# A change to a kernel

A Trainium2 kernel in raw Bass. Each change is traced through the code before it is run; then its result is given, and at the end why.

## The inputs

From the reference program:

~~~python
D_MODEL = 2048
BATCH = 1
SEQ = 256
DEPTH = 2
N_MIXERS = 2
N_RET_LAYERS = (DEPTH + 1) // 2
N_GDN_LAYERS = DEPTH // 2
N_MEM = 256
MIX_WIDTH = 2 * D_MODEL
TOK_WIDTH = 3 * MIX_WIDTH // 4
MEM_WIDTH = MIX_WIDTH - TOK_WIDTH
QK_HEAD_DIM = 128
N_QK_HEADS = TOK_WIDTH // 256
QK_WIDTH = N_QK_HEADS * QK_HEAD_DIM
RET_V_HEAD_DIM = TOK_WIDTH // N_QK_HEADS
GDN_V_HEAD_DIM = 128
N_GDN_V_HEADS = TOK_WIDTH // GDN_V_HEAD_DIM
GDN_GQA = N_GDN_V_HEADS // N_QK_HEADS
MEM_HEADS = 4
MEM_HEAD_DIM = MEM_WIDTH // MEM_HEADS
CONV_WIDTH = 4
CHUNK = 64
ROPE_BASE = 10000.0
CONV_CH = 2 * QK_WIDTH + TOK_WIDTH
RET_COLS = CONV_CH + MEM_WIDTH + MIX_WIDTH
GDN_COLS = RET_COLS + 2 * N_GDN_V_HEADS
DEEPNORM_ALPHA = (2.0 * DEPTH) ** 0.25
DEEPNORM_BETA = (8.0 * DEPTH) ** -0.25
LN_EPS = 1e-5
NORM_EPS = 1e-6
DEPTH_2 = 1
MIX_WIDTH_2 = D_MODEL
POOL_WIDTH = MIX_WIDTH_2 // 2
POOL_WINDOWS = (2, 4, 8, 16)
POOL_GROUP = POOL_WIDTH // len(POOL_WINDOWS)
HGRN_HEAD_DIM = 128
def setup_inputs(seed=0):
    out = dict(first_inputs(seed))
    for name, value in second_inputs(seed + 1).items():
        if name != "x":
            out[name + "_2"] = value
    return out
def setup_inputs(seed=0):
    import zlib
    import numpy as np
    out = dict(_drawn_inputs(seed))
    spreads = {}
    factors = {'ret_norm_g': 8.0,
     'gdn_norm_g': 21.652,
     'pool_b_2': 5.017,
     'mem': 3.738,
     'w_mem_kv': 3.703}
    for name, (base, spread) in spreads.items():
        noise = np.random.default_rng([zlib.crc32(name.encode()), seed]).standard_normal(out[name].shape)
        drawn = base * np.exp(spread * noise) if base else spread * noise
        out[name] = jnp.asarray(drawn.astype(out[name].dtype))
    for name, factor in factors.items():
        out[name] = (out[name] * factor).astype(out[name].dtype)
    return out
~~~

## The kernel

This version passes the check below. Parts that the changes do not touch are left out, as marked.

~~~python
import math
from contextlib import ExitStack
import numpy as np
import concourse.bass as bass
from concourse import mybir
P = 128
SEQ, D = 256, 2048
TT = SEQ // P
MIX = 2 * D
TOK = 3 * MIX // 4
MEMW = MIX - TOK
QKW = TOK // 2
CONV = 2 * QKW + TOK
NVH = TOK // P
COL = 512
KB = 4
HALF = KB * COL // 2
# ... lines 18 to 22 left out
MSCALE = 256.0 ** -0.5
LN_EPS, EPS = 1e-5, 1e-6
FF = 4 * D
FFG = FF // COL
LEVELS = [2 ** i for i in range(7)]
WINDOWS = (2, 4, 8, 16)
TWO_PI = 2 * math.pi
TURN_PARTS = (6.28125, 1.9350051879882812e-03, 3.0199159819567e-07)
ROUND = 1.5 * 2 ** 23
PI_BELOW = 3.1415925
TINY = 2.0 ** -64
C_ID, C_TRI, C_SAME, C_OWN, C_LV = 0, P, 2 * P, 3 * P, 4 * P
SQ = 8
C_PAIR = C_OWN + P // SQ + SQ
C_FREQ = C_LV + 7 * P
C_MAIN = C_FREQ + 64
# ... lines 39 to 53 left out
        size, at = LEVELS[n], C_PAIR + pair_columns(n)
# ... lines 55 to 60 left out
        at = C_DEC + h * 2 * P
# ... lines 62 to 65 left out
        at = C_POOL + n * 3 * P
# ... lines 67 to 99 left out
def fill(phase, step, g=0):
    for bank in range(4):
        before = 0
        for name, rounds, steps in PHASES:
            if name == phase and step in steps[bank]:
                return bank, g * len(steps[bank]) + (before + steps[bank].index(step) + 1)
            before += rounds * len(steps[bank])
    raise KeyError((phase, step))
C_RG, C_GG, C_PB, C_PS, C_LB, C_HW, C_MP, C_LP, N_ROWS = 0, 24, 25, 33, 41, 57, 65, 81, 97
U_KV0 = 0
# ... lines 110 to 116 left out
U_MLP = U_P0 + 6
UNITS = U_MLP + 2 * FFG
# ... lines 119 to 126 left out
def build(nc, x_in, x_turned, mem_turned, columns, pos_in, w_ret, w_gdn, a_log, dt_bias, w_kv, w_out,
# ... lines 128 to 131 left out
    with ExitStack() as ctx:
# ... lines 133 to 136 left out
        def sem(name):
            return ctx.enter_context(nc.semaphore(name))
        raw = [sb(f"raw{j}", KB * COL) for j in range(4)]
        whi = [sb(f"whi{j}", HALF, f32r) for j in range(4)]
        wlo = [sb(f"wlo{j}", HALF, f32r) for j in range(4)]
        a_hi, a_lo = sb("a_hi", 16 * SEQ, f32r), sb("a_lo", 16 * SEQ, f32r)
        b_hi, b_lo = sb("b_hi", KB * SEQ, f32r), sb("b_lo", KB * SEQ, f32r)
        x_sb = sb("x_sb", TT * D)
        kv = sb("kv", 2 * 8 * SEQ)
        mk, mv, y_sb = kv[:, 0:8 * SEQ], kv[:, 8 * SEQ:], kv[:, :]
        cst = sb("cst", C_MAIN)
# ... lines 148 to 150 left out
        small = sb("small", 256)
        gates = sb("gates", 6 * TT * NVH)
        eps_sb, lb, pos_sb = sb("eps_sb", 2), sb("lb", 16), sb("pos_sb", TT, i32)
# ... lines 154 to 160 left out
        dn, dt_, lw, xi, ui, pi = (big[:, k * 1024:(k + 1) * 1024] for k in range(6))
# ... lines 162 to 171 left out
            return small[:, 130 + 2 * n:132 + 2 * n]
        weighted = big[:, 2048:6144]
        def level_mask(n):
            return cst[:, C_LV + n * P:C_LV + (n + 1) * P]
        accs = [psum(f"acc{p}") for p in range(2)]
        banks = [psum(f"bank{p}") for p in range(2)]
# ... lines 178 to 183 stand in the diff
        out_added = sem("out_added")
        filled = [sem(f"filled{b}") for b in range(4)]
        emptied = [sem(f"emptied{b}") for b in range(4)]
        a_hi_in, b_hi_in = sem("a_hi_in"), sem("b_hi_in")
        staged = [sem(f"staged{c}") for c in range(4)]
        signals = {
            "ab_hi": "high part of the gates' weights",
            "ab_lo": "low part of the gates' weights",
            "ab_loaded": "the gates' weights and parameters",
            "branch_ready": "a group's gated output",
# ... lines 194 to 200 stand in the diff
            "y_tile_scaled": "scaled columns of tile 0 of y",
# ... lines 202 to 207 stand in the diff
            "decay_ready": "a group's decays between tokens",
            "sums_stored": "log decays of the delta rule, tokens in columns, in DRAM",
            "rows_here": "a group's log decays on all partitions",
            "taps_ready": "a group's taps",
            "gated": "a tile's output times its gate",
# ... lines 213 to 231 left out
            "ln_stats": "variances of the rows",
            "ln_mean": "minus the means of the rows",
            "logf_ready": "logs of the forget gates",
            "merged": "the lower triangles' columns of both tiles for a level",
            "triangles": "a group's products of keys with their decays",
            "lower_ready": "a group's lower triangles and the inverses of their 8 x 8 squares",
            "squares_placed": "a group's 8 x 8 squares, row by row",
            "mneg": "minus the largest scores",
            "ones_made": "ones and epsilons",
            "out_ready": "a finished piece of the output",
            "pool_hi": "high part of a pooled group",
# ... lines 243 to 249 stand in the diff
            "rows_spread": "a row of gains or offsets on all partitions",
            "scale_ready": "a group's gains",
            "silu_done": "silu of k, of q, or of v",
# ... lines 253 to 258 stand in the diff
            "x_final": "a chunk of x after a norm or a block",
            "x_loaded": "x",
            "y_squared": "sums of squares of y's chunks",
            "y_summed": "and their sums",
        }
        s = {name: sem(name) for name in signals}
        def stage(c):
            return (n1, n0, cv, sq)[c]
        def staged_part(f):
            return stage(f // 2)[:, (f % 2) * COL:(f % 2 + 1) * COL]
        block = ctx.enter_context(nc.Block())
        @block.sync
        def _(sp):
            def load(m, j, first, second):
                if not (isinstance(m, int) and m == 0):
                    sp.wait_ge(lo_ready, 8 * m + 2 * j - 6)
                view = raw[j][:, :].rearrange("p (k c) -> p k c", k=KB)
                for dst, src in ((first[0](view), first[1]), (second[0](view), second[1])):
                    sp.dma_start(dst, src.rearrange("(k p) c -> p k c", p=P)).then_inc(raw_loaded[j], 16)
# ... lines 278 to 282 left out
            def wide_qk(m, w, g):
                for j in range(4):
                    rows = slice(COL * j, COL * (j + 1))
                    load(m, j,
                         (lambda v: v[:, :, 0:256], w[rows, ds(256 * g, 256)]),
                         (lambda v: v[:, :, 256:512], w[rows, ds(QKW + 256 * g, 256)]))
            def tall(m, w, row):
                for j in range(4):
                    for_cols = slice(COL * j, COL * (j + 1))
                    load(m, j,
# ... lines 293 to 307 stand in the diff
            def kv_units(m, layer):
                for c in range(4):
                    if m + c == 0:
                        first_unit(w_kv[0])
                        parameters()
                    else:
                        wide(m + c, w_kv[layer], COL * c)
            def layer(m, w, wo):
# ... lines 316 to 349 left out
            for t in range(TT):
                for c in range(4):
                    if t == 0 and c:
                        sp.wait_ge(s["tile_out"], c)
                    else:
                        sp.wait_ge(s["out_ready"], 2 + c if t else 1)
                    at = t * D + c * COL
                    sp.dma_start(out[0, t * P:(t + 1) * P, c * COL:(c + 1) * COL], x_sb[:, at:at + COL]).then_inc(s["stored"], 16)
            sp.wait_ge(s["stored"], 16 * 8)
        @block.gpsimd
        def _(pool):
            def add_first_tile():
                for c in range(1, 4):
                    at = slice(c * COL, (c + 1) * COL)
                    pool.wait_ge(s["y_tile_scaled"], c)
                    pool.tensor_tensor(x_sb[:, at], weighted[:, at], x_sb[:, at], ALU.add).then_inc(s["tile_out"], 1)
# ... lines 366 to 377 stand in the diff
        def _(pe):
            def loads(step):
                return lambda q: step(q // 2) if q % 2 else None
            def sub_of_new(m, j, pair, start, stop, between, rounded, split):
                for q in (2 * j, 2 * j + 1):
                    pe.wait_ge(hi_ready, 8 * m + q + 1)
                    rounded(q)
                    for w in (whi, wlo):
                        if w is wlo:
                            pe.wait_ge(lo_ready, 8 * m + q + 1)
                        for t in range(TT):
                            for k in range(2):
                                block = (q % 2) * 2 + k
                                at = (4 * j + block) * SEQ + t * P
                                pe.matmul(acc[pair][t][:, :], a_hi[:, at:at + P], w[q % 4][:, k * COL:(k + 1) * COL],
                                          start=start and w is whi and block == 0, stop=False)
                    split(q)
                    for t in range(TT):
                        for k in range(2):
                            block = (q % 2) * 2 + k
                            at = (4 * j + block) * SEQ + t * P
                            w_h = whi[q % 4][:, k * COL:(k + 1) * COL]
                            mm = pe.matmul(acc[pair][t][:, :], a_lo[:, at:at + P], w_h, start=False, stop=stop and block == KB - 1)
                    mm.then_inc(sub_used, 1)
                    if between:
                        between(q)
# ... lines 404 to 423 stand in the diff
                if not (isinstance(added, int) and added <= 0):
                    pe.wait_ge(out_added, 2 * added)
                for j in range(4):
                    sub_of_new(m, j, pair, j == 0, j == 3, between,
                               lambda f: pe.wait_ge(a_hi_in, 8 * count + f + 1), lambda f: (before_low(f), low_in(phase, f)))
            def sub(m, j, hi_t, lo_t, block0, pair, start, stop, between, early=False):
                for q in (2 * j, 2 * j + 1):
                    def product(t, k, a, w, first=False, last=False):
                        block = (q % 2) * 2 + k
                        at = (block0 + block) * SEQ + t * P
                        return pe.matmul(acc[pair][t][:, :], a[:, at:at + P], w[q % 4][:, k * COL:(k + 1) * COL],
                                         start=first and start and block == 0, stop=last and stop and block == KB - 1)
                    if early and q == 2 * j + 1:
                        pe.wait_ge(lo_ready, 8 * m + q + 1)
# ... lines 438 to 444 left out
                    else:
                        pe.wait_ge(hi_ready, 8 * m + q + 1)
# ... lines 447 to 450 left out
                        pe.wait_ge(lo_ready, 8 * m + q + 1)
# ... lines 452 to 454 left out
                    mm.then_inc(sub_used, 1)
# ... lines 456 to 467 left out
            def last_by_tiles(m, b, hi_t, lo_t, block0, pair):
                def products(t, j, ready, parts):
                    dst = acc[(pair + j) % 2][t][:, :]
                    for q in (2 * j, 2 * j + 1):
# ... lines 472 to 479 left out
                        if t == 1 and parts[-1][1] is wlo:
                            mm.then_inc(sub_used, 1)
# ... lines 482 to 732 left out
            def layer(m, w, b0, steps, phase, att, first_steps, placing, count, last_steps=None, spread_first=False):
# ... lines 734 to 824 left out
            def hgrn_level(g, n):
# ... lines 826 to 828 left out
                for hh in range(4):
                    c = slice(hh * P, (hh + 1) * P)
                    left = ks[:, hh * SEQ:hh * SEQ + P] if n == 7 else ks[:, c]
# ... lines 832 to 867 left out
            def pool_maps(g):
                in_place("pool", "da", g)
                in_place("pool", "db", g)
                for n, step in enumerate(("ya", "yb")):
                    dst, done = take("pool", step, g)
                    for c in range(2):
                        for k in range(2):
                            at = 4096 + ((2 * g + n) * 2 + k) * SEQ + c * P
                            mm = pe.matmul(dst[:, c * SEQ:(c + 1) * SEQ], big[:, at:at + P],
# ... lines 877 to 883 stand in the diff
                    pe.wait_ge(s["consts_loaded"], 16)
            kv_units(U_KV0, 0, 0, "mem0", 0, constants_in)
            layer(U_RET, W_RET, 0, ret_steps, "ret", "att0", None, "x0", 1)
            kv_units(U_KV1, W_KV1, 4 * B_L1, "mem1", 2, lambda c: turn_x("x1", x_sb, 1, c))
            def gate_steps(q):
# ... lines 889 to 944 left out
            with pe.Fori(0, (FFG - 2) // 2) as r:
                mlp(2 * r + 1, 1)
                mlp(2 * r + 2, 0)
            mlp(FFG - 1, 1)
            tall(UNITS - 1, B_MLP + FFG - 1, 0, W_MLP + FFG, ("mlp", FFG - 1), after_tall=True, held=0, tiled=True)
        @block.scalar
# ... lines 951 to 957 stand in the diff
                act.activation(whi[q % 4][:, :], raw[j][:, (q % 2) * HALF:(q % 2 + 1) * HALF], ACT.Copy).then_inc(hi_ready, 1)
            def hi(m, j):
                half(m, 2 * j)
                half(m, 2 * j + 1)
            def unit(m, between=None, first=0):
                for q in range(2 * first, 8):
                    half(m, q)
# ... lines 965 to 974 left out
            def wide_out(m, pair, func, dst, norm=None, taken=None):
                act.wait_ge(sub_used, 8 * m + 8)
                if taken is not None:
                    act.wait_ge(wide_taken, 2 * taken)
                for t in range(TT):
                    scale = 1.0 if norm is None else inverse_rms(norm)[:, t:t + 1]
                    act.activation(dst(t), acc[pair][t][:, :], func, scale=scale).then_inc(wide_taken, 1)
# ... lines 982 to 985 left out
            def full(phase, step, g=0):
                b, n = fill(phase, step, g)
                act.wait_ge(filled[b], n)
                return bank[b], emptied[b]
            def copy_out(phase, step, g, dst, src=lambda b: b[:, :], func=ACT.Copy, **kw):
                b, done = full(phase, step, g)
# ... lines 992 to 1004 stand in the diff
                act.activation(bank[b][:, :], staged_part(f), ACT.Copy).then_inc(filled[b], 1)
            def a_part(f, phase, freed, scale=None):
                if phase in STAGED:
                    return from_staged(f, phase, freed)
                if freed:
                    act.wait_ge(sub_used, freed)
                b, _ = full(phase, f"f{f}")
                for k in range(2) if scale is not None else [None]:
                    if k is None:
                        op = act.activation(a_hi[:, f * COL:(f + 1) * COL], b[:, :], ACT.Copy)
                    else:
                        at = f * COL + k * SEQ
                        op = act.activation(a_hi[:, at:at + SEQ], b[:, k * SEQ:(k + 1) * SEQ], ACT.Copy,
                                            scale=cols[:, scale + 2 * f + k:scale + 2 * f + k + 1])
                op.then_inc(a_hi_in, 1)
# ... lines 1020 to 1037 left out
            def b_parts(phase, g, used, scale=None, held=None):
                if used is not None:
                    act.wait_ge(sub_used, 8 * used)
                for n, step in enumerate(("ba", "bb")):
# ... lines 1042 to 1045 left out
                    else:
                        for k in range(2):
                            at = n * COL + k * SEQ
                            op = act.activation(b_hi[:, at:at + SEQ], b[:, k * SEQ:(k + 1) * SEQ], ACT.Copy,
                                                scale=scale(2 * n + k))
                    op.then_inc(b_hi_in, 1)
            def stage_load(c, src):
                act.dma_start(stage(c)[:, :], src[:, c * 1024:(c + 1) * 1024]).then_inc(staged[c], 16)
            def kv_slots(m, w, middle, x_phase, late=lambda: None, later=lambda: None, second=None):
                def v_out(c, n):
                    return lambda q: wide_out(m + n, n % 2, ACT.Copy, lambda t: mv[:, t * 1024 + c * COL:t * 1024 + (c + 1) * COL],
                                              taken=w + n) if q == 2 else None
                def last_k(q):
                    v_out(0, 2)(q)
                    if q in (4, 6):
                        chunk_parts((q - 4) // 2, x_phase, m + 3)
                unit(m + 1, second)
                middle()
                unit(m + 2)
                late()
                unit(m + 3, last_k)
                for q in range(4):
                    half(m + 4, q)
                    if q == 1:
                        later()
                    if q in (0, 2):
                        chunk_parts(2 + q // 2, x_phase, m + 3)
                v_out(1, 3)(2)
            def root(n, dst, src, count, scale):
                act.wait_ge(s["stats"], n)
                act.activation(small[:, dst:dst + count], src, ACT.Sqrt, scale=scale, bias=eps_sb[:, 1:2]).then_inc(s["root_ready"], 1)
            def head_roots(n):
                root(n, 226, small[:, 218:226], 8, 1.0 / P)
            def layer(m, w, b0, steps, phase, att, first_steps=None, after=None, last_steps=lambda q: None,
# ... lines 1080 to 1142 left out
                def weights(g):
                    if g:
                        act.wait_ge(s["att_p_turned"], n_att(att) + g)
                    for t in range(TT):
                        bk, done = full(att, f"s{t}", g)
                        act.wait_ge(s["mneg"], 2 * (n_att(att) + g) + t + 1)
                        for h in range(2):
                            c = 2 * t + h
                            op = act.activation(lw[:, c * SEQ:(c + 1) * SEQ], bk[:, h * SEQ:(h + 1) * SEQ], ACT.Exp,
                                                scale=MSCALE, bias=small[:, 110 + c:111 + c],
# ... lines 1153 to 1195 left out
            def ret_steps(g, n, at, pair):
# ... lines 1197 to 1201 left out
                if n == 18:
                    if not is_first(g):
                        b, c = fill("ret", "o1", g - 1)
                        act.wait_ge(filled[b], c)
# ... lines 1206 to 1210 left out
            def first_tap(dst, tile, step, g):
                b, n = fill("gdn", step, g)
                act.wait_ge(filled[b], n)
                for k in range(2):
                    c = slice(((tile + k) % 4) * SEQ, ((tile + k) % 4 + 1) * SEQ)
                    op = act.activation(dst[:, c], bank[b][:, k * SEQ:(k + 1) * SEQ], ACT.Copy,
                                        scale=small[:, 88 + tile + k:89 + tile + k])
# ... lines 1218 to 1236 left out
            def gdn_steps(g, n, at, pair):
# ... lines 1238 to 1244 left out
                if n == (11 if is_first(g) or isinstance(g, int) and g == 1 else 4):
                    if not is_first(g):
                        b, c = fill("gdn", "n64", g - 1)
                        act.wait_ge(filled[b], c)
# ... lines 1249 to 1256 left out
                    act.activation(dn[:, :], dn[:, :], ACT.Exp, scale=-1.0).then_inc(s["decay_ready"], 1)
                if n == 13:
                    act.wait_ge(s["taps_ready"], g + 1)
                    if not is_first(g):
                        b, c = fill("gdn", "qs", g - 1)
                        act.wait_ge(filled[b], c)
# ... lines 1263 to 1274 left out
                if n == 18:
                    b, c = fill("gdn", "ss", g)
                    act.wait_ge(filled[b], c)
                    act.activation(s_root, bank[b][:, 0:4], ACT.Sqrt, bias=eps_sb[:, 1:2]).then_inc(s["key_root"], 1)
                if n == 18:
                    if not is_first(g):
                        b, c = fill("gdn", "o1", g - 1)
                        act.wait_ge(filled[b], c)
# ... lines 1283 to 1299 left out
                if n in (31, 32):
# ... lines 1301 to 1303 left out
                    for hh in range(4):
                        to = t * COL + hh * P
                        op = act.activation(n1[:, to:to + P], b[:, hh * P:(hh + 1) * P], ACT.Copy,
                                            scale=s_val[:, 4 * t + hh:4 * t + hh + 1])
# ... lines 1308 to 1371 left out
                        for k in {1: (0, 1), 2: (2,)}.get(c, ()):
                            between(k)
                op.then_inc(s["y_squared"], 1)
                act.wait_ge(s["y_summed"], n // 2 + 1)
                rms_root(n)
# ... lines 1377 to 1383 stand in the diff
                               ACT.Sqrt, bias=eps_sb[:, 0:1]).then_inc(s["ln_root"], 1)
            def centre(n):
                if n == 0:
                    act.wait_ge(s["ln_mean"], 1)
                centred("norm0", n)
            def centred(phase, n):
                b, count = fill(phase, f"c{n}")
                act.wait_ge(emptied[b], count - 1)
                at = (n % 2) * D + n // 2 * COL
                act.activation(bank[b][:, :], x_sb[:, at:at + COL], ACT.Identity, bias=small[:, 164 + n % 2:165 + n % 2])\
                    .then_inc(filled[b], 1)
            def scaled_y(phase, n):
# ... lines 1396 to 1398 left out
                act.activation(bank[b][:, :], y_sb[:, at:at + COL], ACT.Copy, scale=inverse_rms(1)[:, n % 2:n % 2 + 1])\
                    .then_inc(filled[b], 1)
# ... lines 1401 to 1409 left out
            def gates_hi():
                act.wait_ge(s["ab_loaded"], 48)
                act.activation(b_hi[:, 0:16 * n48], n0[:, 0:16 * n48], ACT.Copy).then_inc(s["ab_hi"], 1)
            def chunk_mem(c):
                for f in (2 * c, 2 * c + 1):
# ... lines 1415 to 1442 stand in the diff
                ln_rows(0)
            layer(U_RET, W_RET, 0, ret_steps, "ret", "att0", None, after_ret,
                  lambda q: chunk_mem(0) if q == 6 else None)
            for q in range(4):
                half(U_KV1, q)
                if q in (0, 2):
                    chunk_mem(1 + q // 2)
            half(U_KV1, 4)
            chunk_mem(3)
            half(U_KV1, 5)
# ... lines 1453 to 1465 left out
            act.activation(zs[0:n48, 0:SEQ], b[0:n48, 0:SEQ], ACT.Copy).then_inc(emptied[fill("gates", "abt")[0]], 1)
            def gate_steps(q):
                if q == 4:
                    b, _ = full("gates", "ab")
                    ab = b[:, 0:2 * n48].rearrange("p (t c) -> p t c", t=TT)
                    act.activation(gate(2), ab[:, :, NVH:], ACT.Sigmoid).then_inc(s["gate_step"], 1)
                if q == 5:
                    act.wait_ge(s["gate_dve"], 1)
                    act.activation(n1[:, 160:208], n1[:, 112:160], ACT.Exp, scale=-1.0).then_inc(s["gate_step"], 1)
# ... lines 1475 to 1478 left out
            def gate_sums(q):
# ... lines 1480 to 1485 left out
                act.activation(sq[0:n48, 0:P], b[0:n48, 0:P], ACT.Copy).then_inc(done, 1)
                act.wait_ge(done, fill("gates", "turned")[1])
# ... lines 1488 to 1498 left out
            def hgrn_steps(g, q):
# ... lines 1500 to 1508 left out
                if q == 3 + g:
                    for n, step in enumerate(("fa", "fb")):
# ... lines 1511 to 1513 left out
                        act.activation(bank[to][:, :], b[:, :], ACT.Sigmoid, scale=-1.0).then_inc(filled[to], 1)
                        act.activation(b[:, :], b[:, :], ACT.Sigmoid).then_inc(s["forget_ready"], 1)
                if q == 5 + g:
                    for n, step in enumerate(("ga", "gb")):
                        to, c = fill("hgrn", step, g)
                        act.wait_ge(emptied[to], c - 1)
                        act.activation(bank[to][:, :], dn[:, n * COL:(n + 1) * COL], ACT.Ln).then_inc(filled[to], 1)
# ... lines 1521 to 1527 left out
                for n in range(8):
                    if q == (8 + 2 * n if n else 9):
# ... lines 1530 to 1536 left out
                        act.activation(banks[1][:, :], (sq, br)[n % 2][:, :], ACT.Exp).then_inc(s["lev_exp"], 1)
# ... lines 1538 to 1546 left out
            def pool_parts(g):
                act.wait_ge(s["pool_mapped"], g + 1)
                act.activation(a_hi[:, g * KB * SEQ:(g + 1) * KB * SEQ], (sq, br)[g][:, :], ACT.Copy).then_inc(s["pool_hi"], 1)
# ... lines 1550 to 1552 left out
            def in_o0(q):
# ... lines 1554 to 1556 left out
                if q == 6:
                    b, c = fill("hgrn", "o1", 1)
                    act.wait_ge(filled[b], c)
                    act.dma_start(big[:, 2048:2048 + 4 * 384], consts[:, C_POOL:C_POOL + 4 * 384]).then_inc(s["pool_loaded"], 16)
# ... lines 1561 to 1567 left out
            def in_o1(q):
                if q == 2:
                    wide_out(U_P0 + 2, 1, ACT.Copy, tiles(n1), 0)
                if q == 5:
                    b, c = fill("pool", "yb", 0)
                    act.wait_ge(filled[b], c)
# ... lines 1574 to 1586 left out
            def relu_out(g, pair):
                if not (isinstance(g, int) and g == 0):
                    b, n = fill("mlp", "bb", g - 1)
                    act.wait_ge(filled[b], n)
# ... lines 1591 to 1633 left out
        def _(dve):
            tt, ts, stt = dve.tensor_tensor, dve.tensor_scalar, dve.scalar_tensor_tensor
            MUL, ADD, SUB, MAX, MIN = ALU.mult, ALU.add, ALU.subtract, ALU.max, ALU.min
# ... lines 1637 to 1647 left out
            def a_part(f, phase, count, scale=None):
                b, done = full(phase, f"f{f}")
                dve.wait_ge(a_hi_in, 8 * count + f + 1)
                hi = a_hi[:, f * COL:(f + 1) * COL].bitcast(f32)
                lo = a_lo[:, f * COL:(f + 1) * COL]
                if scale is None:
                    op = tt(lo, b[:, :], hi, SUB)
                else:
                    for k in range(2):
                        c = slice(k * SEQ, (k + 1) * SEQ)
                        op = stt(out=lo[:, c], in0=b[:, c], scalar=cols[:, scale + 2 * f + k:scale + 2 * f + k + 1],
                                 in1=hi[:, c], op0=MUL, op1=SUB)
                op.then_inc(done, 1)
# ... lines 1661 to 1826 left out
            def conv(dst, g, begun, tiles, between=lambda tap: None):
                for tap in (2, 1, 0):
                    shift = 3 - tap
# ... lines 1830 to 1856 left out
            rows = by(inv[:, :], 8)
# ... lines 1858 to 1897 left out
            def gdn_base(g):
                b, done = full("gdn", "rep", g)
                low = b[:, :].rearrange("p (m j i) -> p m j i", j=SQ, i=SQ)
# ... lines 1901 to 2046 left out
            def gdn_layer_body(g, at, pair, first=False):
                def queries_and_keys(rows):
                    turn_out("gdn", g, accs[pair], rows, steps=("q", "k"))
                second = isinstance(g, int) and g == 1
# ... lines 2051 to 2061 left out
                dve.wait_ge(sub_used, 8 * at + 8)
# ... lines 2063 to 2096 left out
            def layer(m, w, b0, body, end, att, n_att, beside=lambda j: None):
# ... lines 2098 to 2152 left out
            def norm_by_pieces(i, phase, part):
                def rows(f):
# ... lines 2155 to 2159 left out
                def scaled(f):
                    for t, x in enumerate(rows(f)):
                        stt(out=x, in0=x, scalar=small[:, 162 + t:163 + t], in1=lnw[:, D + f * SEQ:D + (f + 1) * SEQ],
                            op0=MUL, op1=ADD).then_inc(s["x_final"], 1)
# ... lines 2164 to 2178 left out
            def first_layer_norm(after):
# ... lines 2180 to 2182 left out
                for c in range(4):
# ... lines 2184 to 2188 left out
                    for t, (b, _) in enumerate(centred):
                        tt(x_sb[:, t * D + c * COL:t * D + (c + 1) * COL], b[:, :], lnw[:, D + c * COL:D + (c + 1) * COL], ADD)\
# ... lines 2191 to 2193 left out
                    if c in after:
                        after[c]()
            def scale_x():
                return ts(x_sb[:, :], x_sb[:, :], ALPHA, None, MUL)
            def keys(m, w, c):
                dve.wait_ge(sub_used, 8 * (m + c) + 8)
# ... lines 2200 to 2217 stand in the diff
            ts(turns, whole, ROUND, None, SUB)
# ... lines 2219 to 2240 stand in the diff
                if j:
                    a_part(2 * j - 2, "mem1", 2)
                    a_part(2 * j - 1, "mem1", 2)
            layer(U_RET, W_RET, 0, ret_layer_body, ret_last, "att0", 0, mem_beside)
            a_part(6, "mem1", 2)
            a_part(7, "mem1", 2)
# ... lines 2247 to 2260 left out
            stt(out=xs, in0=xa, scalar=-1.0, in1=xa, op0=MUL, op1=MAX).then_inc(s["gate_dve"], 1)
# ... lines 2262 to 2264 left out
            tt(xa, xa, n1[:, 208:256], ADD).then_inc(done, 1)
# ... lines 2266 to 2296 left out
            def invert_tile(n, t):
                dve.wait_ge(s["y_squared"], n // 2 + t + 1)
                dve.tensor_reduce(small[:, 148 + t:149 + t], small[:, 140 + 4 * t:144 + 4 * t], AX.X, ADD).then_inc(s["y_summed"], 1)
                dve.wait_ge(s["rms_root"], n + t + 1)
                scale = dve.reciprocal(inverse_rms(n)[:, t:t + 1], small[:, 242 + 2 * n + t:243 + 2 * n + t])
                if t == 0:
                    scale.then_inc(s["tile_scaled"], 1)
                dve.drain()
            def add_weighted(n, c, t, done):
                at = slice(t * D + c * COL, t * D + (c + 1) * COL)
                stt(out=x_sb[:, at], in0=weighted[:, at], scalar=inverse_rms(n)[:, t:t + 1], in1=x_sb[:, at],
                    op0=MUL, op1=ADD).then_inc(done, 1)
# ... lines 2309 to 2318 left out
            def add_normalised(n, done, phase, part, w):
                dve.wait_ge(s["y_squared"], n // 2 + 1)
                dve.tensor_reduce(small[:, 148:150], by(small[:, 140:148], 2), AX.X, ADD).then_inc(s["y_summed"], 1)
                invert_rms(n).then_inc(s["y_scaled"], 1)
                dve.drain()
                def piece(f):
                    rows = [slice(t * D + f * SEQ, t * D + (f + 1) * SEQ) for t in range(TT)]
                    if f < 2:
                        for t, at in enumerate(rows):
                            stt(out=x_sb[:, at], in0=weighted[:, at], scalar=inverse_rms(n)[:, t:t + 1], in1=x_sb[:, at],
                                op0=MUL, op1=ADD).then_inc(done, 1)
# ... lines 2330 to 2337 left out
            def hgrn_gates(g):
# ... lines 2339 to 2343 left out
                for hh in range(4):
                    low_, rest = (lb[:, k + 4 * g + hh:k + 4 * g + hh + 1] for k in (0, 8))
# ... lines 2346 to 2348 left out
                for n, step in enumerate(("fa", "fb")):
                    b, done = full("hgrn", step, g)
                    ts(dn[:, n * COL:(n + 1) * COL], b[:, :], TINY, None, MAX).then_inc(done, 1)
# ... lines 2352 to 2368 left out
            def hgrn_arg(g, n):
                size = 2 ** n
                left, right = sides(pi, size)
# ... lines 2372 to 2374 left out
                tt(compact(buf[:, COL:], size), mid, left, SUB).then_inc(s["lev_arg"], 1)
            def hgrn_scale(g, n):
# ... lines 2377 to 2383 left out
                right, left = banks[1][:, 0:COL], banks[1][:, COL:]
                if n == 7:
                    tt(compact(qs, size), sides(cv, size)[1], compact(right, size), MUL)
                    tt(sides(ks, size)[0], sides(lw, size)[0], compact(left, size), MUL).then_inc(s["lev_ready"], 1)
                    return
                def part(buf, t, side):
                    return by(buf, 4)[:, :, t * P:(t + 1) * P].rearrange("p h (b two c) -> p h b two c", two=2, c=size)[:, :, :, side, :]
                def half(buf, t):
# ... lines 2392 to 2396 left out
                tt(half(qs, 1), part(lw[:, :], 1, 0), half(left, 1), MUL).then_inc(s["lev_ready"], 1)
# ... lines 2398 to 2499 left out
            m, rows = UNITS - 1, big[:, 0:D]
# ... lines 2501 to 2520 left out
def parameter_columns(inputs):
    rows = np.concatenate([np.ravel(inputs[n]) for n in (
# ... lines 2523 to 2545 left out
~~~

## The check

Each version is built for the chip and then run in the instruction-level simulator with its race detector on. The run must end, and the outputs must be finite and agree with the reference within bounds. A version can fail by a data race, a semaphore race, a deadlock, NaN or inf, wrong values, a read of memory that it has not written, or a refusal by the build. The simulator fills memory that was never written with NaN and refuses most reads of bytes that still belong to an earlier tile. The race detector takes semaphore waits and drains, with what follows from them, as order. Queue order serves between TensorE's matmuls and transposes, except in the row-tile case below; on another engine it does not order a compute instruction's write after an earlier compute instruction's read, whatever the distance. It also counts as data races, when nothing orders them, two engines on one PSUM bank and 32-partition quadrant, reads included; two matmuls from different row tiles of one tiling mode into one bank and quadrant; and two Pool instructions in which different Q7 cores both read or both write the same 16 partitions, the cores being counted from each operand's start partition. A wait on an engine's compute instruction covers its earlier compute instructions. Most reads of SBUF or PSUM bytes last written under another tensor's name are refused, padding included.

## Change 1, to the kernel above

~~~diff
--- before.py
+++ after.py
@@ -178,6 +178,8 @@
         acc = [[accs[p][:, t * COL:(t + 1) * COL] for t in range(TT)] for p in range(2)]
         bank = [banks[b // 2][:, (b % 2) * COL:(b % 2 + 1) * COL] for b in range(4)]
         raw_loaded = [sem(f"raw_loaded{j}") for j in range(4)]
+        first_halves = [sem(f"first_half{j}") for j in range(4)]
+        first_quarter = sem("first_quarter")
         hi_ready, lo_ready = sem("hi_ready"), sem("lo_ready")
         sub_used = sem("sub_used")
         wide_taken = sem("wide_taken")
@@ -194,7 +196,6 @@
             "qk_turned": "rotated q and k of a group, turned",
             "att_q_turned": "a group's q of the attention, turned",
             "att_p_turned": "a group's weights of the attention, turned",
-            "first_half": "the first half of the first weights",
             "first_tile": "tile 0 of the last columns of a block",
             "tile_done": "tile 0 of the third and fourth columns of the last block",
             "tile_scaled": "tile 0's scale of y is there",
@@ -202,6 +203,9 @@
             "tile_out": "finished columns of tile 0",
             "cols_loaded": "parameters' columns",
             "first_staged": "the first blocks of the first operand",
+            "quarter_ready": "the high part of the first quarter of the first weights",
+            "quarter_low": "and its low part",
+            "next_staged": "its second blocks",
             "consts_loaded": "masks and frequencies",
             "conv_begun": "the newest tap of a convolution of q and k, or of v",
             "decay_loaded": "a group's retention decays",
@@ -243,7 +247,9 @@
             "pool_in": "a pooled group's operand",
             "pool_loaded": "pooling's bands and maps",
             "pool_mapped": "a pooled group",
+            "freq_loaded": "the rotation's frequencies",
             "pos_loaded": "positions",
+            "pos_ready": "positions as floats",
             "rms_root": "root mean squares of the rows",
             "y_scaled": "the scales of y's rows",
             "root_ready": "roots for the heads' norms",
@@ -253,6 +259,7 @@
             "squared": "squares of k, or of q",
             "stats": "variances or sums of squares of the heads",
             "stored": "output in DRAM",
+            "angles": "positions times frequencies of a tile",
             "trig_arg": "the rotation's angles",
             "turned_back": "the triangles' inverses of a level, turned",
             "trig_ready": "cosines and sines",
@@ -293,15 +300,20 @@
                          (lambda v: v[:, 0:2, :], w[ds(row, 256), for_cols]),
                          (lambda v: v[:, 2:4, :], w[ds(row + 256, 256), for_cols]))
             def first_unit(w):
-                view = raw[0][:, :].rearrange("p (k c) -> p k c", k=KB)
-                sp.dma_start(view[:, 0:2, :], w[0:2 * P, 0:COL].rearrange("(k p) c -> p k c", p=P)).then_inc(s["first_half"], 16)
-                for k in (2, 3):
-                    sp.dma_start(view[:, k, :], w[P * k:P * (k + 1), 0:COL]).then_inc(raw_loaded[0], 16)
-                for j in range(1, 4):
-                    sp.dma_start(stage(j)[:, :], mem_turned[:, j * 1024:(j + 1) * 1024]).then_inc(staged[j], 16)
-                    load(0, j,
-                         (lambda v: v[:, 0:2, :], w[COL * j:COL * j + 256, 0:COL]),
-                         (lambda v: v[:, 2:4, :], w[COL * j + 256:COL * j + COL, 0:COL]))
+                for j in range(4):
+                    view = raw[j][:, :].rearrange("p (k c) -> p k c", k=KB)
+                    rows = w[COL * j:COL * (j + 1), 0:COL].rearrange("(k p) c -> p k c", p=P)
+                    if j == 0:
+                        sp.dma_start(view[:, 0, :], rows[:, 0, :]).then_inc(first_quarter, 16)
+                        sp.dma_start(view[:, 1, :], rows[:, 1, :]).then_inc(first_halves[j], 16)
+                    else:
+                        sp.dma_start(view[:, 0:2, :], rows[:, 0:2, :]).then_inc(first_halves[j], 16)
+                    if j == 0:
+                        sp.dma_start(staged_part(1), mem_turned[:, COL:2 * COL]).then_inc(s["next_staged"], 16)
+                    for k in (2, 3):
+                        sp.dma_start(view[:, k, :], rows[:, k, :]).then_inc(raw_loaded[j], 16)
+                    if j < 3:
+                        sp.dma_start(stage(j + 1)[:, :], mem_turned[:, (j + 1) * 1024:(j + 2) * 1024]).then_inc(staged[j + 1], 16)
             def parameters():
                 sp.dma_start(cols[:, :], columns[:, :]).then_inc(s["cols_loaded"], 16)
                 sp.dma_start(pos_sb[:, :], pos_in[0].rearrange("(t p) -> p t", p=P), allow_slow_non_contiguous=True).then_inc(s["pos_loaded"], 16)
@@ -366,12 +378,24 @@
             pool.memset(ones[:, :], 1.0).then_inc(s["ones_made"], 1)
             for n, eps in enumerate((LN_EPS, EPS)):
                 pool.memset(eps_sb[:, n:n + 1], eps).then_inc(s["ones_made"], 1)
-            with pool.Fori(0, UNITS) as m:
+            def low(q, c):
+                at = (q % 2) * HALF
+                return pool.tensor_tensor(wlo[q % 4][:, c], raw[q // 2][:, at + c.start:at + c.stop],
+                                          whi[q % 4][:, c].bitcast(f32), ALU.subtract)
+            quarters = slice(0, COL), slice(COL, HALF)
+            for q in range(8):
+                if q == 0:
+                    pool.wait_ge(s["quarter_ready"], 1)
+                    low(q, quarters[0]).then_inc(s["quarter_low"], 1)
+                pool.wait_ge(hi_ready, q + 1)
+                if q:
+                    low(q, quarters[0])
+                low(q, quarters[1]).then_inc(lo_ready, 1)
+            with pool.Fori(1, UNITS) as m:
                 for q in range(8):
-                    raw_half = raw[q // 2][:, (q % 2) * HALF:(q % 2 + 1) * HALF]
                     pool.wait_ge(hi_ready, 8 * m + q + 1)
-                    for c in (slice(0, COL), slice(COL, HALF)):
-                        part = pool.tensor_tensor(wlo[q % 4][:, c], raw_half[:, c], whi[q % 4][:, c].bitcast(f32), ALU.subtract)
+                    for c in quarters:
+                        part = low(q, c)
                     part.then_inc(lo_ready, 1)
             add_first_tile()
         @block.tensor
@@ -404,20 +428,32 @@
             def low_in(phase, f):
                 in_place(phase, f"f{f}")
             def first_of_all(m, pair, phase, count):
+                def product(q, k, a, w, start=False, stop=False):
+                    for t in range(TT):
+                        at = (2 * q + k) * SEQ + t * P
+                        mm = pe.matmul(acc[pair][t][:, :], a[:, at:at + P], w[q % 4][:, k * COL:(k + 1) * COL], start=start, stop=stop)
+                    return mm
                 for q in range(8):
-                    pe.wait_ge(hi_ready, 8 * m + q + 1)
                     pe.wait_ge(a_hi_in, 8 * count + q + 1)
-                    for part, (a, w) in enumerate(((a_hi, whi), (a_lo, whi), (a_hi, wlo))):
-                        if part == 1:
-                            low_in(phase, q)
-                        if part == 2:
-                            pe.wait_ge(lo_ready, 8 * m + q + 1)
-                        for t in range(TT):
-                            for k in range(2):
-                                at = (2 * q + k) * SEQ + t * P
-                                mm = pe.matmul(acc[pair][t][:, :], a[:, at:at + P], w[q % 4][:, k * COL:(k + 1) * COL],
-                                               start=q + k + part == 0, stop=q == 7 and k + part == 3)
-                    mm.then_inc(sub_used, 1)
+                    if q == 0:
+                        pe.wait_ge(s["quarter_ready"], 1)
+                    else:
+                        pe.wait_ge(hi_ready, 8 * m + q + 1)
+                    product(q, 0, a_hi, whi, q == 0)
+                    if q == 0:
+                        pe.wait_ge(hi_ready, 8 * m + 1)
+                    product(q, 1, a_hi, whi)
+                    low_in(phase, q)
+                    product(q, 0, a_lo, whi)
+                    product(q, 1, a_lo, whi)
+                    if q == 0:
+                        pe.wait_ge(s["quarter_low"], 1)
+                    else:
+                        pe.wait_ge(lo_ready, 8 * m + q + 1)
+                    product(q, 0, a_hi, wlo)
+                    if q == 0:
+                        pe.wait_ge(lo_ready, 8 * m + 1)
+                    product(q, 1, a_hi, wlo, stop=q == 7).then_inc(sub_used, 1)
             def wide_of_new(m, pair, taken, added, between, phase, count, before_low=lambda q: None):
                 if not (isinstance(taken, int) and taken == 0):
                     pe.wait_ge(wide_taken, 2 * taken)
@@ -877,7 +913,7 @@
                                            cv[:, (2 * n + k) * SEQ:(2 * n + k + 1) * SEQ], start=k == 0, stop=k == 1)
                     mm.then_inc(done, 1)
             pe.wait_ge(s["ones_made"], 1)
-            for n in range(20):
+            for n in range(14):
                 pe.matmul(acc[1][0][:, 0:P], ones[:, :], ones[:, :], start=True, stop=True)
             def constants_in(c):
                 if c == 0:
@@ -951,7 +987,9 @@
         def _(act):
             def half(m, q):
                 j = q // 2
-                if q % 2 == 0:
+                if isinstance(m, int) and m == U_KV0:
+                    act.wait_ge(*((first_halves[j], 16) if q % 2 == 0 else (raw_loaded[j], 32)))
+                elif q % 2 == 0:
                     act.wait_ge(raw_loaded[j], 32 * m + 32)
                 if not (isinstance(m, int) and 8 * m + q < 4):
                     act.wait_ge(sub_used, 8 * m + q - 3)
@@ -992,13 +1030,15 @@
                 act.activation(dst, src(b), func, **kw).then_inc(done, 1)
             def from_staged(f, phase, freed):
                 layer = STAGED.index(phase)
-                if layer == 0 and f == 0:
-                    act.wait_ge(s["first_staged"], 16)
+                if layer == 0 and f < 2:
+                    act.wait_ge(s[("first_staged", "next_staged")[f]], 16)
                 else:
-                    act.wait_ge(staged[f // 2], 16 * layer + 16)
+                    act.wait_ge(staged[f // 2], 16 * layer + (16 if f > 1 else 0))
                 if freed:
                     act.wait_ge(sub_used, freed)
                 act.activation(a_hi[:, f * COL:(f + 1) * COL], staged_part(f), ACT.Copy).then_inc(a_hi_in, 1)
+                to_bank(f, phase)
+            def to_bank(f, phase):
                 b, n = fill(phase, f"f{f}")
                 if n > 1:
                     act.wait_ge(emptied[b], n - 1)
@@ -1377,7 +1417,6 @@
             def broadcast(dst, row):
                 act.dma_start(dst, row.partition_broadcast(P)).then_inc(s["rows_spread"], 16)
             act.dma_start(staged_part(0), mem_turned[:, 0:COL]).then_inc(s["first_staged"], 16)
-            act.dma_start(staged_part(1), mem_turned[:, COL:2 * COL]).then_inc(staged[0], 16)
             def layer_norm(i):
                 act.wait_ge(s["ln_stats"], i + 1)
                 act.activation(small[:, 160:162], small[:, 156:160].rearrange("p (n two) -> p n two", two=2)[:, :, 1],
@@ -1415,28 +1454,43 @@
                     a_part(f, "mem1", 8 * (U_ATT0 + (4, 4, 6, 7)[c]))
             def rotation_and_bound():
                 act.wait_ge(s["trig_arg"], 1)
-                act.activation(gates[:, 0:4 * 64], gates[:, 0:4 * 64], ACT.Sin).then_inc(s["trig_ready"], 1)
+                act.activation(gates[:, 0:4 * 64], banks[1][:, 0:4 * 64], ACT.Sin).then_inc(s["trig_ready"], 1)
                 act.wait_ge(s["lb_arg"], 1)
+                act.activation(lb[:, 8:16], lb[:, 0:8], ACT.Sigmoid, scale=-1.0)
                 act.activation(lb[:, 0:8], lb[:, 0:8], ACT.Sigmoid).then_inc(s["lb_ready"], 1)
             act.wait_ge(s["ones_made"], 3)
             act.activation(small[:, 254:255], ones[:, 0:1], ACT.Copy)
-            a_part(0, "mem0", 0)
-            act.wait_ge(s["first_half"], 16)
-            act.activation(whi[0][:, :], raw[0][:, 0:HALF], ACT.Copy).then_inc(hi_ready, 1)
-            a_part(1, "mem0", 0)
-            act.wait_ge(raw_loaded[0], 32)
-            act.activation(whi[1][:, :], raw[0][:, HALF:2 * HALF], ACT.Copy).then_inc(hi_ready, 1)
-            for f in range(2, 8):
+            act.wait_ge(first_quarter, 16)
+            act.activation(whi[0][:, 0:COL], raw[0][:, 0:COL], ACT.Copy).then_inc(s["quarter_ready"], 1)
+            act.wait_ge(first_halves[0], 16)
+            act.activation(whi[0][:, COL:HALF], raw[0][:, COL:HALF], ACT.Copy).then_inc(hi_ready, 1)
+            act.wait_ge(a_hi_in, 1)
+            to_bank(0, "mem0")
+            for f in range(1, 8):
                 a_part(f, "mem0", 0)
                 half(U_KV0, f)
-            for c in range(4):
-                b, n = fill("mem0", f"f{2 * c + 1}")
-                act.wait_ge(filled[b], n)
-                stage_load(c, x_turned)
-            act.dma_start(cst[:, :], consts[:, 0:C_MAIN]).then_inc(s["consts_loaded"], 16)
-            act.dma_start(x_sb[:, :].rearrange("p (t c) -> p t c", t=TT), x_in[0].rearrange("(t p) c -> p t c", p=P)).then_inc(s["x_loaded"], 16)
+            act.dma_start(cst[:, C_FREQ:C_MAIN], consts[:, C_FREQ:C_MAIN]).then_inc(s["freq_loaded"], 16)
+            act.dma_start(cst[:, 0:C_FREQ], consts[:, 0:C_FREQ]).then_inc(s["consts_loaded"], 16)
+            act.wait_ge(s["pos_loaded"], 16)
+            act.activation(small[:, 0:TT], pos_sb[:, :], ACT.Copy).then_inc(s["pos_ready"], 1)
+            act.wait_ge(s["pos_ready"], 1)
+            act.wait_ge(s["freq_loaded"], 16)
+            for t in range(TT):
+                act.activation(gates[:, P + t * 64:P + (t + 1) * 64], cst[:, C_FREQ:C_FREQ + 64], ACT.Copy,
+                               scale=small[:, t:t + 1]).then_inc(s["angles"], 1)
             act.wait_ge(s["cols_loaded"], 16)
-            kv_slots(U_KV0, 0, lambda: None, "x0", rotation_and_bound)
+            def turned_x_loaded():
+                for c in range(4):
+                    b, n = fill("mem0", f"f{2 * c + 1}")
+                    act.wait_ge(filled[b], n)
+                    stage_load(c, x_turned)
+            def x_loaded():
+                rotation_and_bound()
+                for c in range(2):
+                    at = slice(c * 2 * COL, (c + 1) * 2 * COL)
+                    act.dma_start(x_sb[:, :].rearrange("p (t c) -> p t c", t=TT)[:, :, at],
+                                  x_in[0].rearrange("(t p) c -> p t c", p=P)[:, :, at]).then_inc(s["x_loaded"], 16)
+            kv_slots(U_KV0, 0, turned_x_loaded, "x0", x_loaded)
             def after_ret():
                 for c in range(4):
                     stage_load(c, mem_turned)
@@ -2200,18 +2254,15 @@
                 if w + c:
                     dve.wait_ge(wide_taken, 2 * (w + c))
                 turn(mk[:, c * 1024:(c + 1) * 1024], accs[c][:, :]).then_inc(wide_taken, 2)
+            dve.wait_ge(s["first_staged"], 16)
+            dve.tensor_copy(a_hi[:, 0:COL], staged_part(0)).then_inc(a_hi_in, 1)
+            dve.wait_ge(a_hi_in, 1)
             a_parts("mem0", 0)
             keys(U_KV0, 0, 0)
-            dve.wait_ge(s["pos_loaded"], 16)
-            dve.wait_ge(s["consts_loaded"], 16)
-            dve.tensor_copy(small[:, 0:TT], pos_sb[:, :])
-            dve.drain()
-            for t in range(TT):
-                ts(gates[:, P + t * 64:P + (t + 1) * 64], cst[:, C_FREQ:C_FREQ + 64], small[:, t:t + 1], None, MUL)
-            dve.drain()
-            turns, whole = dn[:, 0:2 * P], dn[:, 2 * P:4 * P]
+            dve.wait_ge(s["angles"], TT)
+            angle, turns, whole, rest = gates[:, P:2 * P], banks[0][:, 0:2 * P], banks[0][:, 2 * P:4 * P], banks[1][:, 0:2 * P]
             for k, shift in enumerate((0.25, 0.0)):
-                ts(turns[:, k * P:(k + 1) * P], gates[:, P:2 * P], 1 / TWO_PI, shift, MUL, ADD)
+                ts(turns[:, k * P:(k + 1) * P], angle, 1 / TWO_PI, shift, MUL, ADD)
             dve.drain()
             ts(whole, turns, ROUND, None, ADD)
             dve.drain()
@@ -2219,22 +2270,20 @@
             dve.drain()
             for n, part in enumerate(TURN_PARTS):
                 for k in (0, 1):
-                    to = gates[:, k * P:(k + 1) * P]
-                    stt(out=to, in0=turns[:, k * P:(k + 1) * P], scalar=-part, in1=gates[:, P:2 * P] if n == 0 else to, op0=MUL, op1=ADD)
-                    if n == 0 and k == 0:
-                        dve.drain()
-                dve.drain()
-            ts(gates[:, 0:P], gates[:, 0:P], math.pi / 2, None, ADD)
+                    left = gates[:, k * P:(k + 1) * P]
+                    to = rest[:, k * P:(k + 1) * P] if n == len(TURN_PARTS) - 1 else left
+                    stt(out=to, in0=turns[:, k * P:(k + 1) * P], scalar=-part, in1=angle if n == 0 else left, op0=MUL, op1=ADD)
+                dve.drain()
+            ts(rest[:, 0:P], rest[:, 0:P], math.pi / 2, None, ADD)
             dve.drain()
-            ts(gates[:, 0:2 * P], gates[:, 0:2 * P], PI_BELOW, -PI_BELOW, MIN, MAX).then_inc(s["trig_arg"], 1)
+            ts(rest, rest, PI_BELOW, -PI_BELOW, MIN, MAX).then_inc(s["trig_arg"], 1)
             keys(U_KV0, 0, 1)
             dve.wait_ge(s["cols_loaded"], 16)
             tt(lb[:, 0:8], cols[:, C_LB:C_LB + 8], cols[:, C_LB + 8:C_LB + 16], SUB).then_inc(s["lb_arg"], 1)
             dve.wait_ge(s["lb_ready"], 1)
-            ts(lb[:, 8:16], lb[:, 0:8], -1.0, 1.0, MUL, ADD)
             dve.wait_ge(s["trig_ready"], 1)
             a_parts("x0", 1)
-            dve.wait_ge(s["x_loaded"], 16)
+            dve.wait_ge(s["x_loaded"], 32)
             scale_x()
             dve.drain()
             def mem_beside(j):
~~~

### Trace

1. The hunks in order.
 - Semaphores: `first_halves[4]`, `first_quarter`, and the names `quarter_ready`, `quarter_low`, `next_staged`, `freq_loaded`, `pos_ready`, `angles` are added. `first_half` goes.
 - `first_unit`: weights for `raw[0..3]` arrive in quarters or halves, with `staged_part(1)` on `next_staged` and `stage(1..3)` on `staged[1..3]`.
 - Pool: unit 0 is peeled, with `low()` on quarters of `wlo`. The Fori starts at 1.
 - PE: `first_of_all` is reordered by 128-row block. Warm-up goes from 20 to 14 matmuls.
 - ACT: `half` has new waits for unit 0, `from_staged` has new counts, and `to_bank` is split off.
 - ACT: the Sin reads `banks[1]`, and a second Sigmoid writes `lb[:, 8:16]`. Startup computes positions and angles, and `x_sb` loads in two pieces later.
 - DVE: copies `a_hi` block 0. The angle chain uses `banks[0]` and `banks[1]`, one drain is gone, and the `lb` complement is gone.

2. Raw loads. For j = 0: `first_quarter` reaches 16, `first_halves[0]` 16, and `raw_loaded[0]` 2 × 16 = 32. For j = 1..3: `first_halves[j]` 16 and `raw_loaded[j]` 32. ACT's `half(0, q)` waits 16 for even q and 32 for odd q. Unit 1 waits `32 * 1 + 32 = 64`, and `load` adds 32 there. Every wait asks for the full count, which the Trainium skill's DMA page requires. The counts agree.

3. Staged counts. `staged[0]` lost its 16 from `staged_part(1)`. For layer 0, f = 0 and 1 wait on `first_staged` and `next_staged`, and f = 2..7 wait for 16. For layer 1, f = 0, 1 ask `16 * 1 + 0 = 16`, met by `stage_load(0, ...)`, and f > 1 ask 32, from 16 + 16. The counts close.

4. Who increments `a_hi_in`? DVE adds 1 after `tensor_copy(a_hi[:, 0:COL], ...)`. ACT runs `act.wait_ge(a_hi_in, 1)` before `to_bank(0, "mem0")` and only then `a_part(1)`, which adds the second. The two increments are ordered. ACT's read of `staged_part(0)` follows that wait, which follows `first_staged`. Closed.

5. Pool unit 0. For q = 0, `quarter_ready` 1 comes from ACT after `whi[0][:, 0:COL]`, and `low` writes `wlo[0][:, 0:512]`. Then `hi_ready` 1 is awaited and 512..1024 is written, with `lo_ready` 1. For q = 4, `hi_ready` 5 requires ACT's `sub_used` 1, so PE has finished with `wlo[0]`. For q = 7, `lo_ready` is 8, and the Fori at m = 1 continues from `hi_ready` 9. PE's q = 0 waits for the weights are `quarter_ready`, `hi_ready` 1, `quarter_low`, `lo_ready` 1, and for q = 7 the last product has `stop=True`. The start flag is set only at q = 0, k = 0, once for each t; t = 0 and t = 1 are different 2 KiB banks. No accumulation group is cut.

6. The angles on ACT. `pos_loaded` 16 is awaited, `small[:, 0:TT]` is written, and `pos_ready` 1 is awaited before it is used as scale. `freq_loaded` 16 covers the 64 frequency columns. Two activations raise `angles` to 2, and DVE waits `TT` = 2. The write to `gates[:, 128:256]` is ordered before DVE's reads.

7. PSUM as scratch for the angles. Can DVE's writes of `banks[0]` meet its own earlier `a_parts("mem0", 0)` reads? `keys(U_KV0, 0, 0)` first waits `sub_used` 8, and PE reaches it after `low_in(phase, q)`; the body of `in_place` is left out, but its name and the `done` increment of `a_part` point to a wait on `emptied`. On ACT, the later `x0` chunk writes follow `rotation_and_bound`, because `late()` precedes `unit(m + 3, last_k)`, and `half(m + 3, 4)` waits a `sub_used` that depends on a `hi_ready` raised after the Sin. Each DVE instruction here has at most one PSUM tensor input: `stt` takes `turns` from PSUM and `in1` from SBUF. Outputs are 4 bytes wide. These operands are legal.

8. The angle chain by hand. `angle` is `gates[:, P:2*P]`, columns 128..255. `TURN_PARTS` has 3 members, so `rest` is the target only at n = 2.
 - n = 0, k = 0: `left` = columns 0..127, `in1=angle` reads 128..255, and the output is 0..127.
 - n = 0, k = 1: `left` = columns 128..255, `in1=angle` reads them, and the output goes to 128..255.
 - Then `dve.drain()`.
 Is anything between the read of 128..255 by k = 0 and the write of 128..255 by k = 1? The deleted lines `if n == 0 and k == 0:` and `dve.drain()` stood there. The new loop has its only drain after both k. The two `stt` carry no semaphore and no wait. Under the stated check, queue order on VectorE does not order a write after an earlier read. The accesses overlap over 128 columns on all partitions, with nothing ordering them.

9. Do later trips repeat it? At n = 1, k = 0 uses 0..127 only and k = 1 uses 128..255 only. At n = 2 they read those and write `banks[1]`. No further overlap; the trip n = 0 alone is affected.

10. The added Sigmoid on ACT. `act.activation(lb[:, 8:16], lb[:, 0:8], ACT.Sigmoid, scale=-1.0)` reads `lb[:, 0:8]`. The next line `act.activation(lb[:, 0:8], lb[:, 0:8], ACT.Sigmoid).then_inc(s["lb_ready"], 1)` writes those 8 columns. No wait or drain stands between them on the scalar engine. This is a second write after an unordered read of the same bytes. The values are sound: sigmoid(-z) = 1 - sigmoid(z).

11. `x_sb` now comes in two DMAs on `x_loaded`, and DVE waits 32, the whole sum. Its ACT issue follows the waits in `rotation_and_bound`, and DVE's wait comes after `lb_ready` and `trig_ready`, both raised there, and after `a_parts("x0", 1)`, whose parts ACT writes only after that issue. No cycle appears.

12. Weighing. Counts, staging, the peeled unit and PSUM operands close. Two write-after-read pairs stay open on every schedule: `gates[:, P:2*P]` on VectorE, where the drain was removed, and `lb[:, 0:8]` on ScalarE. The order of elements in a queue would probably keep the values right, but the detector does not take queue order there. The forecast is a data race, most probably first at the angle chain.

Verdict before the run: it fails with a data race (chance of passing: 4 in 100).

### Result

The version passed the check.

## Why change 1 passed

A near version was refused by the build:

~~~text
AssertionError: scalar_tensor_tensor: in0 and in1 cannot both be in PSUM; an instruction reads at most one non-scalar input from PSUM (copy one to SBUF first)
  line 2591, in kernel: build(nc, *args, out)
  line 1687, in build: @block.vector
  line 2274, in _: stt(out=to, in0=turns[:, k * P:(k + 1) * P], scalar=-part, in1=angle if n == 0 else to, op0=MUL, op1=ADD)
~~~

From that version to this one:

~~~diff
--- before.py
+++ after.py
@@ -2271,6 +2271,7 @@
             for n, part in enumerate(TURN_PARTS):
                 for k in (0, 1):
-                    to = rest[:, k * P:(k + 1) * P]
-                    stt(out=to, in0=turns[:, k * P:(k + 1) * P], scalar=-part, in1=angle if n == 0 else to, op0=MUL, op1=ADD)
+                    left = gates[:, k * P:(k + 1) * P]
+                    to = rest[:, k * P:(k + 1) * P] if n == len(TURN_PARTS) - 1 else left
+                    stt(out=to, in0=turns[:, k * P:(k + 1) * P], scalar=-part, in1=angle if n == 0 else left, op0=MUL, op1=ADD)
                 dve.drain()
             ts(rest[:, 0:P], rest[:, 0:P], math.pi / 2, None, ADD)
~~~

The closest break is the `stt` in the `TURN_PARTS` loop. `turns` is in `banks[0]` and `rest` in `banks[1]`, both PSUM, so running partial angles kept in `rest` would give that instruction two PSUM tensor inputs.

The near version had `to = rest[:, k * P:(k + 1) * P]` on every trip and `in1=angle if n == 0 else to`. At n = 0 `angle` is SBUF and legal; at n = 1 `in1` is `rest`. The build stopped there: "in0 and in1 cannot both be in PSUM". The deciding rule comes from that message. The Trainium skill's PSUM page agrees: a VectorE instruction takes at most one tensor input from PSUM, and on the chip the second reads as zeros.

This version keeps partial results in `left = gates[:, k * P:(k + 1) * P]`, which is SBUF. Only n = 2, the last of three parts, writes `rest`, and its `in1` is still `left`. Each `stt` therefore has one PSUM input, and `act.activation(gates[:, 0:4 * 64], banks[1][:, 0:4 * 64], ACT.Sin)` finds the final angles in PSUM.

Two reads followed by an in-place write, in `gates` and in `lb`, also passed the race detector. The likely reason is that each writer itself reads exactly the bytes it overwrites, behind the earlier read; no message states this.

The trace in hindsight. The forecast was wrong. Steps 8 and 10 went wrong. Step 8 took the `k = 0` read of `angle` and the `k = 1` write to `gates[:, 128:256]` as a race because the drain between them was removed. Step 10 did the same with the two Sigmoids on `lb[:, 0:8]`. Both assumed, without checking, that the queue-order rule covers a writer that reads the same bytes in place.

The passing kernel already prints the pattern: `act.activation(bank[to][:, :], b[:, :], ACT.Sigmoid, scale=-1.0).then_inc(filled[to], 1)`, then at once `act.activation(b[:, :], b[:, :], ACT.Sigmoid)`. No wait or drain stands between them, and that version passes.

Step 12 repeats the error; neither pair is a fault in the passing version, as far as the simulator shows. Step 7 did close the real risk, noting that `in1` comes from SBUF, but did not rank it as the riskiest place.

To carry over. When intermediates move from SBUF to PSUM, check both tensor inputs of each VectorE instruction on every loop trip. Before calling a removed drain a race, check whether the earlier access is a read and the later writer, on the same engine, itself reads exactly the bytes it overwrites, and whether the passing kernel already has that pattern.
